# A change to a kernel

A Trainium2 kernel in raw Bass. Each change is traced through the code before it is run; then its result is given, and at the end why.

## The inputs

From the reference program:

~~~python
D_MODEL = 1024
BATCH = 1
SEQ = 512
DEPTH = 2
N_A_LAYERS = DEPTH // 2
N_B_LAYERS = DEPTH - N_A_LAYERS
D_FF = 2816
RWKV_HEAD = 64
RWKV_HEADS = D_MODEL // RWKV_HEAD
LORA_DECAY = 64
LORA_AAA = 64
LORA_GATE = 160
RWKV_LN_EPS = 64e-5
N_SHIFT_MIX = 6
DIFF_HEAD = 64
DIFF_HEADS = D_MODEL // (2 * DIFF_HEAD)
DIFF_V_HEAD = 2 * DIFF_HEAD
Q_BLOCK = 128
NORM_EPS = 1e-6
SUBLN_EPS = 1e-5
DEPTH_2 = 1
GRID_W = 64
CTX_LEN = 256
MLA_HEADS = 8
MLA_NOPE = 64
MLA_ROPE = 32
MLA_V = 64
Q_LORA = 256
KV_LORA = 128
MLA_WIDTH = MLA_HEADS * MLA_V
NA_HEADS = 8
NA_DIM = 64
NA_KR = 8
NA_KC = 16
NA_WIDTH = NA_HEADS * NA_DIM
ROPE_THETA = 10000.0
EPS = 1e-6
KV_SPLITS = (KV_LORA, MLA_ROPE, NA_WIDTH, NA_WIDTH)
Q_SPLITS = (Q_LORA, MLA_WIDTH, NA_WIDTH, NA_WIDTH, D_MODEL, D_MODEL)
KV_COLS = KV_LORA + MLA_ROPE + 2 * NA_WIDTH
IN_WIDTH = KV_COLS + Q_LORA + MLA_WIDTH + 2 * NA_WIDTH + 2 * D_MODEL
_drawn_inputs = setup_inputs
def setup_inputs(seed=0):
    out = dict(first_inputs(seed))
    for name, value in second_inputs(seed + 1).items():
        if name != "x":
            out[name + "_2"] = value
    return out
def setup_inputs(seed=0):
    import zlib
    import numpy as np
    out = dict(_drawn_inputs(seed))
    spreads = {}
    factors = {'ffn_norm': 3.217,
     'mix_norm': 4.511,
     'rwkv_w1': 8.0,
     'rwkv_w2': 8.0,
     'rwkv_a0': 4.823,
     'rwkv_k_k': 64.0,
     'rwkv_k_a': 8.0,
     'rwkv_ln_g': 53.89,
     'rwkv_ln_b': 50.595,
     'kv_norm': 6.767,
     'k_norm': 8.0,
     'diff_q_norm': 8.0,
     'diff_subln': 64.0,
     'ctx_2': 7.004,
     'c_ctx_2': 2.956,
     'b_mod_2': 8.0,
     'norm_g_2': 8.0,
     'g_cq_2': 8.0,
     'w_uq_2': 6.849,
     'g_ckv_2': 8.0,
     'rpb_2': 64.0}
    for name, (base, spread) in spreads.items():
        noise = np.random.default_rng([zlib.crc32(name.encode()), seed]).standard_normal(out[name].shape)
        drawn = base * np.exp(spread * noise) if base else spread * noise
        out[name] = __import__('jax').numpy.asarray(drawn.astype(out[name].dtype))
    for name, factor in factors.items():
        out[name] = (out[name] * factor).astype(out[name].dtype)
    return out
~~~

## The kernel

This version passes the check below. Parts that the changes do not touch are left out, as marked.

~~~python
import math
from contextlib import ExitStack
import numpy as np
import concourse.bass as bass
from concourse import mybir
F32 = mybir.dt.float32
F32R = mybir.dt.float32r
ALU = mybir.AluOpType
ACT = mybir.ActivationFunctionType
AX_X = mybir.AxisListType.X
P = 128
C = 1024
KC = C // P
T = 512
# ... lines 15 to 31 left out
RAW, CONV, AHEAD = 4, 3, 2
# ... lines 33 to 49 left out
    def at(self, key):
        return self.sem, self.count[key]
    def by(self, key):
        self.made += self.step
        assert self.count[key] == self.made, (key, self.count[key], self.made)
        return self.sem, self.step
# ... lines 56 to 60 left out
    def by(self):
        self.made += 1
        return self.sem, 1
# ... lines 64 to 80 left out
def program(nc, I, K, out):
    with ExitStack() as ctx:
        def sb(name, shape, dt=F32, on=None):
            return (on or ctx).enter_context(nc.sbuf_tensor(name, shape, dt))
        def signal(name, keys=(), step=1):
            return Signal(ctx.enter_context(nc.semaphore(name)), keys, step)
        def steps(name):
            return Steps(ctx.enter_context(nc.semaphore(name)))
        units, layer = [], {}
# ... lines 90 to 103 left out
        def dense(w, step=512, c0=0, c1=None, **kw):
            c1 = c1 or w.shape[1]
            return plan(w.shape[0], [([columns(w, c, min(c + step, c1))], min(step, c1 - c))
                                     for c in range(c0, c1, step)], **kw)
        FFN_PARTS = ((0, KF // 2 + 1), (KF // 2 + 1, KF))
        FFN_AT = (("ffn00", 0, 0), ("ffn01", 0, 1), ("ffn10", 1, 0), ("ffn11", 1, 1))
        def ffn_plan(name, l, s):
            w_in, w_out = I["ffn_w_in"][l, s], I["ffn_w_out"][l, s]
            for part, (f0, f1) in enumerate(FFN_PARTS):
                layer[name, "up", part] = plan(
                    C, [([columns(w_in, f * P, (f + 2) * P), columns(w_in, F + f * P, F + (f + 2) * P)], 512)
                        for f in range(f0, f1, 2)])
                layer[name, "down", part] = dense(w_out[f0 * P:f1 * P, :])
        w_in2, w_ukv, w_uq = I["w_in_2"][0], I["w_ukv_2"][0], I["w_uq_2"][0]
        span, at = {}, 0
        for n, w in (("ckv", 128), ("kr", 32), ("kb", 512), ("vb", 512), ("cq", 256), ("za", 512),
                     ("qb", 512), ("zb", 512), ("ga", 1024), ("gb", 1024)):
# ... lines 121 to 129 stand in the diff
        for m in range(KC):
            for n in ("w2", "a2", "g2"):
                layer[n, m] = dense(I[f"rwkv_{n}"][0], c0=m * P, c1=m * P + P, direct=True, nk=1,
                                    base=64 if n == "a2" else 0)
            layer["v", m] = pair_plan(2, m)
            if m < MOD_BLOCKS:
                layer["mod", m] = plan(C, [([columns(I["w_mod_2"][0], m * T, (m + 1) * T)], T)], direct=True)
            if m + 1 < KC:
                layer["r", m + 1] = pair_plan(0, m + 1)
        layer["rwkv_o"] = dense(I["rwkv_w_o"][0])
        ffn_plan(*FFN_AT[1])
        layer["kv"] = dense(I["w_kv"])
        layer["keys"], layer["values"] = layer["kv"][0:2], layer["kv"][2:4]
        ffn_plan(*FFN_AT[2])
        layer["q"] = dense(I["diff_w_q"][0])
        layer["diff_o"] = dense(I["diff_w_o"][0])
        ffn_plan(*FFN_AT[3])
        layer["ckv"] = plan(C, [([columns(w_in2, 0, 160)], 160)])
        layer["uk"] = dense(w_ukv)
# ... lines 149 to 169 left out
        jobs, block_jobs, emptied = [], {}, {}
        evac_a, evac_d = signal("banks_emptied_act"), signal("banks_emptied_dve")
# ... lines 172 to 177 left out
        def add_jobs(stage, bi, by, n, extras=0, paired=False, width=T):
            ids, fresh = [], {}
            for i in range(n + extras):
                col, opens = 0, True
                if paired and i >= n and (i - n) % 2:
                    b, col, opens = jobs[-1]["bank"], CTX, False
                else:
                    b = take_bank()
                who = by[i] if isinstance(by, (list, tuple)) else by
                jobs.append(dict(bank=b, col=col, opens=opens, i=i % n if i >= n else i, extra=i >= n, by=who,
                                 before=bank_jobs.get(b, []) if opens else [], paired=paired and i >= n))
                ids.append(len(jobs) - 1)
                fresh.setdefault(b, []).append(ids[-1])
                (evac_a if who == "act" else evac_d).expect(ids[-1])
            bank_jobs.update(fresh)
            block_jobs[stage, bi] = ids
            return ids
        def emptied_at(j):
            return (evac_a if jobs[j]["by"] == "act" else evac_d).at(j)
        def add_dense(stage, by, n=None, **kw):
# ... lines 198 to 206 left out
        def done_at(stage, bi, i):
            return dense_done.at(("job", block_jobs[stage, bi][i]))
        def ready_at(stage, k):
            return emptied_at(block_jobs[stage, k // 4][k % 4])
        def last_of(stage, k, nk=2):
            return dense_done.at(("unit", layer[stage][-1][k // nk]))
# ... lines 213 to 223 left out
        op_hi, op_lo = signal("operand_hi_made"), signal("operand_lo_made")
# ... lines 225 to 240 left out
        def feed_plan(name, tiles=KC):
# ... lines 242 to 244 left out
        def operand_plan(name, tiles=KC):
# ... lines 246 to 256 left out
        def ffn_signals(name, fed):
            for part, (f0, f1) in enumerate(FFN_PARTS):
                for bi in range((f1 - f0) // 2):
                    add_jobs_of(name, part, bi)
                for bi, ids in enumerate(layer[name, "down", part]):
                    made = add_jobs((name, "down", part), bi, "dve", 4)
# ... lines 263 to 272 left out
        def add_jobs_of(name, part, bi):
            made = add_jobs((name, "up", part), bi, "dve", 4)
            block_done(made, layer[name, "up", part][bi])
        add_jobs("in", 0, "dve", 4)
        add_jobs("in", 1, "dve", 4)
        feed_plan("in")
        operand_plan("ffn00")
        rms_plan("ffn00")
# ... lines 281 to 292 stand in the diff
            return ((["lora"] if half == 0 else []) + ["decay", "norm", "keys", "terms", "pairs"]
                    + [(s, lv) for lv in range(5) for s in "xd"] + ["refine", "full", "w", "gh", "z"]
                    + [("s", c) for c in ((1, 2, 3) if half == 0 else (0, 1, 2))] + ["out", "var", "y"])
        def wkv_uses(half):
            use = [("lw", "act", "za"), ("la", "act", "a"), ("lg", "act", "g")] if half == 0 else []
            use += [("kk", "dve", "n2"), ("mq0", "dve", "mq0"), ("mq1", "dve", "mq1"), ("bx0", "dve", "sd0"),
# ... lines 299 to 308 left out
        def step_of(use):
            if use in ("lw", "la", "lg"):
                return "lora"
# ... lines 312 to 412 left out
        for job in add_jobs("q_spread", 0, "dve", KC - HEAD_TAIL):
# ... lines 414 to 536 left out
        ps = ctx.enter_context(nc.psum_tensor("banks", [P, 8, T], F32))
# ... lines 538 to 567 left out
        def vec(name, k=0):
            return vecs[:, column[name] + k:column[name] + k + 1]
# ... lines 570 to 578 left out
        with ExitStack() as ph:
            rkv = [sb(n, [P, KC, T], on=ph) for n in ("mixed_r", "k", "mixed_v")]
            lora = [sb(n, [P, T], on=ph) for n in ("lora_w_a", "lora_g", "lora_g_rest")]
# ... lines 582 to 586 left out
            with ExitStack() as ph2:
                h_shift = sb("h_shifted", [P, KC, T + 1], on=ph2)
                dx = sb("dx", [P, KC, T], on=ph2)
                mixed = sb("mixed", [P, 4, T], on=ph2)
            with ExitStack() as ph2:
                carry = sb("state_carried", [P, 2, P], on=ph2)
# ... lines 593 to 665 left out
        joined = lambda a: a.rearrange("p q t -> p (q t)")
        chunks = lambda a: a.rearrange("p (c t) -> p c t", t=CHUNK)
        blocks = lambda a: a.rearrange("p (b t) -> p b t", t=P)
# ... lines 669 to 674 stand in the diff
                    self.t = [x[:, 4 * lane + i // 2, (i % 2) * HT:(i % 2 + 1) * HT] for i in range(8)]
                    self.ar, self.bt, self.kt = ar_[:, lane], bk_[:, lane, 0], bk_[:, lane, 1]
                    self.av, self.w, self.mq, self.nq = av_[:, lane], blocks(op_raw[:, 0, 4 * lane]), mq_[:, lane], nq_[:, lane]
# ... lines 678 to 698 left out
        wkv_ready, carry_clear = signal("wkv_constants", [0]), signal("carry_clear", [0])
# ... lines 700 to 715 left out
        def pe_program(pe):
# ... lines 717 to 719 left out
            def dense_pass(stage, operand, ready, natural=False, spans=None, extra=None, extra_ready=None, hook=None):
                for bi, ids in enumerate(layer[stage]):
                    width, made = units[ids[0]]["width"], block_jobs[stage, bi]
                    for ui, uid in enumerate(ids):
                        u = units[uid]
                        pe.wait_ge(*weights_lo.at(uid))
                        for j in made:
                            job = jobs[j]
                            c0, m = spans[job["i"]] if spans else (job["i"] * P, P)
                            hi, lo = extra if job["extra"] else operand
                            for kk in range(u["nk"]):
                                k = u["k0"] + kk
                                first, last = k == 0, uid == ids[-1] and kk == u["nk"] - 1
                                if bi == 0 and job["i"] == 0:
                                    pe.wait_ge(*(extra_ready if job["extra"] else ready)(k))
                                if first:
                                    for before in job["before"]:
                                        pe.wait_ge(*emptied_at(before))
                                xh, xl = hi[:, k], lo[:, k]
                                wh, wl = (ring[:, u["slot"], kk] for ring in (ring_hi, ring_lo))
                                if natural:
                                    o = ps[:, job["bank"], 0:width]
                                    wh, wl = wh[:, 0:width], wl[:, 0:width]
                                    xh, xl = xh[:, c0:c0 + m], xl[:, c0:c0 + m]
                                    terms = ((xh, wh), (xh, wl), (xl, wh))
                                else:
                                    n = xh.shape[1]
                                    o = ps[0:m, job["bank"], job["col"]:job["col"] + n]
                                    wh, wl = wh[:, c0:c0 + m], wl[:, c0:c0 + m]
                                    terms = ((wh, xh), (wh, xl), (wl, xh))
                                skip = dict(skip_group_check=True) if job["paired"] else {}
                                for t, (l, r) in enumerate(terms):
                                    mm = nc.tensor.matmul(o, l, r, start=first and t == 0 and job["opens"],
                                                          stop=last and t == 2, **skip)
                            if uid == ids[-1]:
                                mm.then_inc(*dense_done.by(("job", j)))
                            elif j == made[-1]:
                                mm.then_inc(*dense_done.by(("unit", uid)))
                        if hook:
                            hook(bi, ui)
            def rms_pass(name, fed, free, tiles=KC, w=T):
                pe.wait_ge(*summed.at((fed, tiles - 1)))
# ... lines 762 to 806 left out
                    mm = nc.tensor.transpose(ps[:, jobs[job]["bank"], tb * P:(tb + 1) * P],
                                             x_rows[:, tb, k * P:(k + 1) * P], ident[:, :])
                mm.then_inc(*x_turned.by(k))
            ffn("ffn00", "in", vectors_ready.at(0))
            pe.wait_ge(*summed.at(("ffn00", KC - 1)))
# ... lines 812 to 817 stand in the diff
                    pe.wait_ge(*arrived[u["ring"]].at(uid))
                    for kk in range(u["nk"]):
                        k = u["k0"] + kk
                        pe.wait_ge(*mixed_made.at((n, k)))
                        for i, c0, c1, p0 in outs:
                            job = jobs[block_jobs["lora", 0][i]]
                            if k == 0:
# ... lines 825 to 833 stand in the diff
            pe.wait_ge(*x_spilled.at(0))
            def between(kind, n, k):
                if kind == "turn":
                    pe.wait_ge(*fill_act.at(("row", n)))
# ... lines 838 to 840 left out
                elif kind == "mod":
                    uid = layer["mod", n][0][k // 2]
                    pe.wait_ge(*arrived[units[uid]["ring"]].at(uid))
# ... lines 844 to 846 left out
                    mm = nc.tensor.matmul(ps[0:2, MISC_BANK], sc[:, k], ring_raw[:, units[uid]["ring"], k % 2, :],
# ... lines 848 to 850 left out
                else:
                    uid = layer[kind, n][0][0]
                    if k == 0:
                        pe.wait_ge(*arrived[units[uid]["ring"]].at(uid))
                        if n == 0:
                            pe.wait_ge(*mixed_made.at((kind, KC - 1)))
# ... lines 857 to 864 left out
            for place, (lane, m, half, step) in enumerate(WKV_ORDER):
# ... lines 866 to 873 left out
                def at(event):
                    return m, half, event
# ... lines 876 to 898 left out
                elif step == "decay":
                    b = bank("kk")
                    pe.wait_ge(*by_act.at(at("sq")))
                    nc.tensor.matmul(ps[:, b, 0:HT], headsum[:, :], L.t[7], start=True,
                                     stop=True).then_inc(*by_pe.by(at("kk")))
# ... lines 904 to 1098 left out
                        mm = nc.tensor.matmul(ps[e * HEAD:(e + 1) * HEAD, jobs[job]["bank"], tb * P:(tb + 1) * P],
                                              head_cols[:, i, tb, e:e + 1].broadcast_to([P, HEAD]), ident[:, :],
                                              start=True, stop=True)
# ... lines 1102 to 1237 left out
                        mm = nc.tensor.transpose(ps[:, jobs[job]["bank"], tb * P:(tb + 1) * P],
                                                 o_all[:, tb, k * P:(k + 1) * P], ident[:, :])
# ... lines 1240 to 1253 left out
                    mm = nc.tensor.transpose(ps[:, jobs[job]["bank"], tb * P:(tb + 1) * P],
                                             normed[:, k, tb * P:(tb + 1) * P], ident[:, :])
                mm.then_inc(*out_turned.by(k))
        def act_program(act):
# ... lines 1258 to 1261 left out
            def convert(uid):
                while made[0] < min(len(units), uid + 1 + AHEAD):
                    i = made[0]
                    u = units[i]
                    made[0] += 1
                    if u["direct"]:
                        continue
                    p, n, w = u["part"], u["nk"], u["width"]
                    act.wait_ge(*arrived[u["ring"]].at(i))
                    if u["conv"] >= CONV:
                        act.wait_ge(*dense_done.at(("unit", converted[u["conv"] - CONV])))
                    nc.scalar.activation(ring_hi[0:p, u["slot"], 0:n, 0:w], ring_raw[0:p, u["ring"], 0:n, 0:w],
                                         ACT.Copy).then_inc(*weights_hi.by(i))
# ... lines 1275 to 1285 left out
            def put_hi(name, k, dst, src, ready, free=None, scale=None):
                act.wait_ge(*ready)
                if free:
                    act.wait_ge(*free)
                kw = {} if scale is None else dict(scale=scale)
                nc.scalar.activation(dst, src, ACT.Copy, **kw).then_inc(*op_hi.by((name, k)))
# ... lines 1292 to 1301 left out
            def ffn(name, new_root, hidden_free, fed, side=None):
                for part, (f0, f1) in enumerate(FFN_PARTS):
                    for bi, ids in enumerate(layer[name, "up", part]):
# ... lines 1305 to 1313 left out
                        for i in range(2):
                            f, at = f0 + 2 * bi + i, 2 * bi + i
                            act.wait_ge(*gate_made.at((name, f)))
                            if part:
                                act.wait_ge(*last_of((name, "down", 0), at))
                            elif hidden_free:
                                act.wait_ge(*hidden_free(at))
                            nc.scalar.activation(hidden[name][0][:, at], hidden[name][2][:, (2 * bi + i) % 3, 2],
                                                 ACT.Copy).then_inc(*hidden_hi.by((name, f)))
# ... lines 1323 to 1349 left out
            for k in range(KC):
                if k == 2:
                    convert(0)
                square("in", k, x[:, k], ready_at("in", k), None)
                put_hi("ffn00", k, op[0][:, k], x[:, k], ready_at("in", k), scale=vec("ffn_norm", k))
            for j, n in enumerate(("c_2", "c_ctx_2")):
                silu = nc.scalar.activation(sc[:, :, j], vecs[:, column[n]:column[n] + KC], ACT.Silu)
            silu.then_inc(*sc_ready.by(0))
# ... lines 1358 to 1363 stand in the diff
                    convert(uid)
                act.wait_ge(*lora_done.at((n, KC - 1)))
# ... lines 1366 to 1380 stand in the diff
                for kind, n in FILL_ACT.get(place, ()):
                    act.wait_ge(*fill_pe.at(("mod" if kind == "row" else kind, n, KC - 1)))
                    if kind == "r":
                        if n >= 2:
                            act.wait_ge(*done_in(lane_dve, n - 2, 1, "bonus0"))
                        nc.scalar.activation(op_raw[:, 1, n % 2], ps[:, MISC_BANK], ACT.Copy).then_inc(*fill_act.by(("r", n)))
                    elif kind == "v":
                        nc.scalar.activation(v_[:, n % 2], ps[:, MISC_BANK], ACT.Copy).then_inc(*fill_act.by(("v", n)))
                    else:
                        nc.scalar.activation(row[:, :], ps[0:2, MISC_BANK], ACT.Copy).then_inc(*fill_act.by(("row", n)))
# ... lines 1391 to 1395 left out
                def at(event):
                    return m, half, event
                if step == "lora":
# ... lines 1399 to 1401 left out
                    nc.scalar.activation(L.lwt, ps[:, bank("lw")], ACT.Sigmoid,
                                         bias=vec("rwkv_w0", m)).then_inc(*by_act.by(at("za")))
                    act.wait_ge(*by_pe.at(at("la")))
                    nc.scalar.activation(L.at, ps[:, bank("la")], ACT.Sigmoid,
                                         bias=vec("rwkv_a0", m)).then_inc(*by_act.by(at("a")))
                    act.wait_ge(*by_pe.at(at("lg")))
                    nc.scalar.activation(L.gt, ps[:, bank("lg")], ACT.Copy).then_inc(*by_act.by(at("g")))
                elif step == "decay":
                    if tiles_free:
                        act.wait_ge(*tiles_free)
                    nc.scalar.activation(L.t[7], L.k, ACT.Square,
                                         scale=vec("rwkv_k_k", m)).then_inc(*by_act.by(at("sq")))
# ... lines 1414 to 1422 left out
                elif step == "pairs":
                    act.wait_ge(*by_pool.at(at("mi")))
                    nc.scalar.activation(L.mh, L.mq[:, :, 0, :], ACT.Copy).then_inc(*by_act.by(at("mh")))
                elif step[0] == "x" and step[1]:
# ... lines 1427 to 1434 left out
                    else:
                        nc.scalar.activation((L.bn, L.kn, L.vn)[lv - 2], blocks(ps[:, b, 0:HT]),
                                             ACT.Copy).then_inc(*by_act.by(at(f"tr{lv}")))
                elif step[0] == "d":
                    lv = step[1]
                    act.wait_ge(*by_pe.at(at(f"i{lv}")))
                    nc.scalar.activation(L.inv, blocks(ps[:, bank(f"i{lv}")]), ACT.Copy).then_inc(*by_act.by(at(f"ii{lv}")))
                    nc.scalar.activation(L.inv_t, blocks(ps[:, bank(f"t{lv}")]), ACT.Copy).then_inc(*by_act.by(at(f"it{lv}")))
                elif step == "full":
                    act.wait_ge(*by_pe.at(at("full")))
                    nc.scalar.activation(L.full, blocks(ps[:, bank("full")]), ACT.Copy).then_inc(*by_act.by(at("full")))
                elif step == "w":
                    act.wait_ge(*by_pe.at(at("w")))
                    nc.scalar.activation(L.w, blocks(ps[:, bank("w")]), ACT.Copy).then_inc(*by_act.by(at("w")))
# ... lines 1449 to 1455 left out
                elif step == "y":
                    act.wait_ge(*by_pe.at(at("yt")))
                    nc.scalar.activation(L.t[5], ps[:, bank("yt"), 0:HT], ACT.Identity, scale=vec("rwkv_ln_g", m),
                                         bias=vec("rwkv_ln_b", m)).then_inc(*by_act.by(at("yl")))
# ... lines 1460 to 1681 left out
            for k in range(KC):
                job = block_jobs["out", k // 4][k % 4]
                if jobs[job]["by"] == "act":
                    act.wait_ge(*out_turned.at(k))
                    nc.scalar.activation(o_rows[:, :, k * P:(k + 1) * P],
                                         ps[:, jobs[job]["bank"]].rearrange("p (b c) -> p b c", c=P),
                                         ACT.Copy).then_inc(*evac_a.by(job))
        def dve_program(dve):
# ... lines 1690 to 1693 left out
            def convert(uid):
                while made[0] < min(len(units), uid + 1 + AHEAD):
                    i = made[0]
                    u = units[i]
                    made[0] += 1
                    if u["direct"]:
                        continue
                    p, n, w = u["part"], u["nk"], u["width"]
                    dve.wait_ge(*weights_hi.at(i))
                    nc.vector.tensor_tensor(ring_lo[0:p, u["slot"], 0:n, 0:w], ring_raw[0:p, u["ring"], 0:n, 0:w],
                                            f32(ring_hi[0:p, u["slot"], 0:n, 0:w]),
                                            ALU.subtract).then_inc(*weights_lo.by(i))
# ... lines 1706 to 1709 left out
            def add_square(name, k, free=None, w=T):
# ... lines 1711 to 1715 left out
                else:
                    dve.wait_ge(*summed.at((name, k - 1)))
                    nc.vector.tensor_tensor(sq_sum[:, 0:w], sq_sum[:, 0:w], sq[:, k % 2, 0:w],
                                            ALU.add).then_inc(*summed.by((name, k)))
            def put_lo(name, k, pair, src, scale=None):
                hi, lo = pair
                dve.wait_ge(*op_hi.at((name, k)))
                if scale is None:
                    nc.vector.tensor_tensor(lo, src, f32(hi), ALU.subtract).then_inc(*op_lo.by((name, k)))
                else:
                    nc.vector.scalar_tensor_tensor(out=lo, in0=src, scalar=scale, in1=f32(hi), op0=ALU.mult,
                                                   op1=ALU.subtract).then_inc(*op_lo.by((name, k)))
            def op_pair(k):
                return op[0][:, k], op[1][:, k]
# ... lines 1730 to 1735 left out
            def ffn(name, rms_name, fed, x_before, new_root=True, side=None):
                for part, (f0, f1) in enumerate(FFN_PARTS):
                    for bi, ids in enumerate(layer[name, "up", part]):
# ... lines 1739 to 1745 left out
                        for i, job in enumerate(block_jobs[(name, "up", part), bi]):
                            dve.wait_ge(*done_at((name, "up", part), bi, i))
                            nc.vector.tensor_tensor(tmp[:, (2 * bi + i % 2) % 3, i // 2], ps[:, jobs[job]["bank"]],
                                                    rstd[:, :], ALU.mult).then_inc(*evac_d.by(job))
# ... lines 1750 to 1762 left out
                    for bi, ids in enumerate(layer[name, "down", part]):
                        for uid in ids:
                            convert(uid)
                        for i, job in enumerate(block_jobs[(name, "down", part), bi]):
                            k = 4 * bi + i
                            dve.wait_ge(*done_at((name, "down", part), bi, i))
# ... lines 1769 to 1773 left out
                            nc.vector.scalar_tensor_tensor(out=x[:, k], in0=ps[:, jobs[job]["bank"]], scalar=0.5,
                                                           in1=x[:, k], op0=ALU.mult,
                                                           op1=ALU.add).then_inc(*evac_d.by(job))
# ... lines 1777 to 1794 left out
            for k in range(KC):
                job = block_jobs["in", k // 4][k % 4]
                if k == 2:
                    convert(0)
                dve.wait_ge(*x_turned.at(k))
                nc.vector.tensor_copy(x[:, k], ps[:, jobs[job]["bank"]]).then_inc(*evac_d.by(job))
                add_square("in", k)
                put_lo("ffn00", k, op_pair(k), x[:, k], vec("ffn_norm", k))
            ffn("ffn00", "ffn00", lambda k: add_square("ffn00", k, rms_sum.at("ffn00")),
                lambda k: (ready_at("in", k), op_hi.at(("ffn00", k))))
            h = h_shift
            inverse_columns("mix")
# ... lines 1807 to 1813 stand in the diff
                    dve.wait_ge(*dve_own.now())
# ... lines 1815 to 1846 stand in the diff
            dve.wait_ge(*x_spilled.at(0))
            dve.wait_ge(*masks_in.last())
            dve.wait_ge(*carry_clear.at(0))
            nb, ng = column["b_mod_2"], column["norm_g_2"]
            for place, (lane, m, half, step) in enumerate(WKV_ORDER):
                for kind, i in FILL_DVE.get(place, ()):
                    n = 4 * i
                    dve.wait_ge(*fill_pe.at(("turn", i, 0)))
                    nc.vector.tensor_tensor(mod[:, n:n + 4, :], ps[:, MISC_BANK, 0:8].rearrange("p (i j) -> p i j", j=2),
                                            vecs[:, nb + n:nb + n + 4].unsqueeze(2).broadcast_to([P, 4, 2]),
                                            ALU.add).then_inc(*fill_dve.by(("mod", i)))
# ... lines 1858 to 1863 left out
                def at(event):
                    return m, half, event
# ... lines 1866 to 1874 left out
                elif step == "decay":
# ... lines 1876 to 1878 left out
                    nc.vector.tensor_tensor_scan(L.t[1], run[:, :], lw_t, 0.0, ALU.mult,
                                                 ALU.add).then_inc(*by_dve.by(at("cs")))
                    dve.wait_ge(*by_dve.at(at("cs")))
                    nc.vector.tensor_tensor(L.t[6], L.t[1], lw_t, ALU.subtract).then_inc(*by_dve.by(at("cl")))
                    dve.wait_ge(*by_pe.at(at("kk")))
                    nc.vector.tensor_scalar(L.t[7], ps[:, bank("kk"), 0:HT], 1e-24, None,
                                            ALU.max).then_inc(*by_dve.by(at("n2")))
# ... lines 1886 to 1888 left out
                elif step == "keys":
# ... lines 1890 to 1895 left out
                    nc.vector.scalar_tensor_tensor(out=L.t[5], in0=L.k, scalar=vec("rwkv_k_k", m), in1=L.t[7],
                                                   op0=ALU.mult, op1=ALU.mult).then_inc(*by_dve.by(at("kk")))
                    dve.wait_ge(*by_act.at(at("ea")))
                    dve.wait_ge(*by_dve.at(at("kk")))
# ... lines 1900 to 1930 left out
                elif step == "refine":
                    dve.wait_ge(*by_pe.at(at("rx")))
                    nc.vector.scalar_tensor_tensor(out=L.xm, in0=blocks(ps[:, bank("rx")]), scalar=-1.0,
                                                   in1=f32(two_ident).unsqueeze(1).broadcast_to([P, 4, P]), op0=ALU.mult,
                                                   op1=ALU.add).then_inc(*by_dve.by(at("rx")))
# ... lines 1936 to 1956 left out
                elif step == "z":
                    dve.wait_ge(*by_pe.at(at("z")))
                    nc.vector.tensor_tensor(blocks(L.t[3]), blocks(ps[:, bank("z"), 0:HT]), L.ar[:, :, 1, :],
                                            ALU.add).then_inc(*by_dve.by(at("z")))
# ... lines 1961 to 2015 left out
                                nc.vector.tensor_tensor(x[:, k], ps[:, jobs[job]["bank"]], x[:, k],
                                                        ALU.add).then_inc(*evac_d.by(job))
# ... lines 2018 to 2043 left out
                    nc.vector.tensor_tensor(kT[:, 4 * bi + i], ps[:, jobs[job]["bank"]], rstd[:, :],
                                            ALU.mult).then_inc(*evac_d.by(job))
# ... lines 2046 to 2054 left out
                                nc.vector.tensor_scalar(V[:, i, bi * T:(bi + 1) * T], ps[:, jobs[job]["bank"]],
                                                        rcol[:, i:i + 1], None, ALU.mult).then_inc(*evac_d.by(job))
# ... lines 2057 to 2062 left out
                                nc.vector.tensor_scalar(V[:, i, bi * T:(bi + 1) * T], ps[:, jobs[job]["bank"]],
                                                        rcol[:, i:i + 1], None, ALU.mult).then_inc(*evac_d.by(job))
# ... lines 2065 to 2096 left out
                    nc.vector.tensor_tensor(q[:, 4 * bi + i], ps[:, jobs[job]["bank"]], rstd[:, :],
                                            ALU.mult).then_inc(*evac_d.by(job))
# ... lines 2099 to 2199 left out
                nc.vector.tensor_copy(dst, ps[p, j["bank"], j["col"]:j["col"] + w]).then_inc(*evac_d.by(job))
# ... lines 2201 to 2216 left out
            nc.vector.tensor_tensor(ka[rows, 0, 0:T], ka[rows, 0, 0:T], o_mla[rows, 1, :],
                                    ALU.add).then_inc(*kr_done.by("x"))
# ... lines 2219 to 2229 left out
            for bi, ids in enumerate(layer["uq"]):
                for uid in ids:
                    convert(uid)
                for hd in range(4 * bi, 4 * bi + 4):
# ... lines 2234 to 2239 left out
                    nc.vector.tensor_tensor(qa[:, hd], qa[:, hd], s, ALU.add).then_inc(*q_done.by(hd))
            def attention(name, o_all, scale):
                turned_ = probs[name][1]
                for hd, lane, s in ATTN_ORDER:
# ... lines 2244 to 2246 left out
                    if s == 0 and name == "na":
# ... lines 2248 to 2251 left out
                        nc.vector.tensor_tensor(ps[:, A], ps[:, A],
                                                bias[:, lane, e0:e0 + NA_KR, :].rearrange("p e c -> p (e c)"),
                                                ALU.add).then_inc(*own.by((name, "bias", hd, tb)))
# ... lines 2255 to 2282 left out
            for z in "ab":
                convert_all("z" + z)
                for k, job in enumerate(block_jobs["turn_z" + z, 0]):
                    dve.wait_ge(*gate_turned.at((z, k)))
                    dve.wait_ge(*ready_at("z" + z, k))
                    if k >= 2:
                        dve.wait_ge(*op_lo.at(("gated_" + z, k - 2)))
                    nc.vector.tensor_tensor(gtmp[:, k % 2], ps[:, jobs[job]["bank"]], z_[:, k],
                                            ALU.mult).then_inc(*evac_d.by(job))
                    put_lo("gated_" + z, k, (gated[0][:, k], gated[1][:, k]), gtmp[:, k % 2])
                convert_all("g" + z)
                for bi, ids in enumerate(layer["w_o" + z]):
                    for uid in ids:
                        convert(uid)
                    for i, job in enumerate(block_jobs["w_o" + z, bi]):
                        k = 4 * bi + i
                        dve.wait_ge(*done_at("w_o" + z, bi, i))
                        dve.wait_ge(*ready_at("g" + z, k))
                        if z == "a":
                            nc.vector.tensor_tensor(y_[:, k], ps[:, jobs[job]["bank"]], g_[:, k],
                                                    ALU.mult).then_inc(*evac_d.by(job))
                        else:
                            nc.vector.tensor_tensor(g_[:, k], ps[:, jobs[job]["bank"]], g_[:, k],
                                                    ALU.mult).then_inc(*evac_d.by(job))
                            dve.wait_ge(*ready_at("w_ob", k))
                            nc.vector.tensor_tensor(y_[:, k], y_[:, k], g_[:, k], ALU.add).then_inc(*yy_made.by(k))
# ... lines 2309 to 2311 left out
            for bi, ids in enumerate(layer["w_out"]):
                for uid in ids:
                    convert(uid)
                for i, job in enumerate(block_jobs["w_out", bi]):
                    k = 4 * bi + i
                    dve.wait_ge(*done_at("w_out", bi, i))
                    nc.vector.scalar_tensor_tensor(out=x[:, k], in0=ps[:, jobs[job]["bank"]],
                                                   scalar=mod[:, 2 * KC + k, 0:1], in1=x[:, k], op0=ALU.mult,
                                                   op1=ALU.add).then_inc(*evac_d.by(job))
# ... lines 2321 to 2325 left out
            for k in range(KC):
                nc.vector.scalar_tensor_tensor(out=normed[:, k], in0=x[:, k], scalar=vec("final_g_2", k),
# ... lines 2328 to 2334 left out
        def pool_program(pool):
            nc.gpsimd.memset(ones[:, :], 1.0)
            for i, v in enumerate(EPS_VALUES):
                last = nc.gpsimd.memset(eps[:, i:i + 1], v)
            last.then_inc(*constants_made.by(0))
            for sem, value in ends["k"]:
                pool.wait_ge(sem, value)
            nc.gpsimd.memset(carry[:, :, :], 0.0).then_inc(*carry_clear.by(0))
            pool.wait_ge(*carry_clear.at(0))
            pool.wait_ge(*wkv_ready.at(0))
            pool.wait_ge(*x_spilled.at(0))
            pool.wait_ge(*masks_in.last())
            i4 = ident[:, :].unsqueeze(1).broadcast_to([P, 4, P])
            for lane, m, half, step in WKV_ORDER:
                L = Lane(lane, m, half)
                by_act, by_dve, by_pool = lane_act[lane], lane_dve[lane], lane_pool[lane]
                def at(event):
                    return m, half, event
                if step == "pairs":
# ... lines 2354 to 2361 left out
                    nc.gpsimd.tensor_tensor(L.mq[:, :, 0, :], L.mq[:, :, 0, :], i4, ALU.add).then_inc(*by_pool.by(at("mi")))
                    pool.wait_ge(*by_dve.at(at("sd1")))
                    nc.gpsimd.tensor_tensor(L.inv, f32(L.inv), i4, ALU.add).then_inc(*by_pool.by(at("inv")))
# ... lines 2365 to 2384 left out
            for hd in range(NA_HEADS):
                s = hd % LANES
                pool.wait_ge(*bias_in[s].at((hd, 1)))
                nc.gpsimd.tensor_tensor(bias[:, s], bias[:, s], wmask[:, :].unsqueeze(1).broadcast_to([P, NA_OFF, GRID_W]),
                                        ALU.add).then_inc(*bias_masked.by(hd))
        def sp_program(sp):
            sent = [0]
            def weights(upto):
                while sent[0] < min(len(units), upto):
                    i = sent[0]
                    u = units[i]
                    sent[0] += 1
                    if i >= RAW:
                        was = units[i - RAW]
                        if was["direct"]:
                            sp.wait_ge(*direct_done[i - RAW])
                        else:
                            sp.wait_ge(*weights_lo.at(i - RAW))
                    n, p, at, p0 = u["nk"], u["part"], 0, u["base"]
                    for piece, view in enumerate(u["views"]):
                        src = view(u["k0"] * P, n * p, p)
                        width = int(np.prod(src.shape[2:]))
                        if n > 2:
                            dst = joined(ring_raw[:, u["ring"]]).rearrange("p (k n) -> p k n", n=width)
                        else:
                            dst = ring_raw[p0:p0 + p, u["ring"], 0:n, at:at + width]
                        if n == 1:
                            dst, src = dst[:, 0], src[:, 0]
                        if len(src.shape) == 3 and n == 1:
                            dst = dst.rearrange("p (a b) -> p a b", b=src.shape[2])
                        nc.sync.dma_start(dst, src).then_inc(*arrived[u["ring"]].by((i, piece)))
                        at += width
# ... lines 2417 to 2430 left out
            def through(stage):
                return layer[stage][-1][-1] + 1
            nc.sync.dma_start(ident[:, :], K["ident"]).then_inc(*consts_in.by(0))
            nc.sync.dma_start(headsum[:, :], K["headsum"]).then_inc(*consts_in.by(1))
            rows = I["x"][0].rearrange("(b p) c -> p b c", p=P)
            for i in range(2):
                nc.sync.dma_start(x_rows[:, :, i * T:(i + 1) * T], rows[:, :, i * T:(i + 1) * T]).then_inc(*x_in[i].by(0))
            sp.wait_ge(*packs_clear.at(0))
# ... lines 2439 to 2448 left out
            weights(through(("ffn00", "down", 1)) + AHEAD)
            for k in range(KC):
                sp.wait_ge(*ready_at(("ffn00", "down", 1), k))
# ... lines 2452 to 2459 stand in the diff
                sp.wait_ge(sem, value)
            nc.sync.dma_start(x[:, :, :], x_kept).then_inc(*x_back.by(0))
            weights(through(("ffn10", "down", 1)) + AHEAD)
            for k in range(KC):
                sp.wait_ge(*ready_at(("ffn10", "down", 1), k))
            nc.sync.dma_start(lam[0:1, 0:4 * HEAD], K["flat_diff_lambda"]).then_inc(*lam_in.by(0))
            nc.sync.dma_start(dist[:, :], K["dist"]).then_inc(*dist_in.by(0))
            weights(through("q") + RAW)
            for sem, value in ends["diff"]:
                sp.wait_ge(sem, value)
            nc.sync.dma_start(c_in[:, :, :], I["ctx_2"][0].rearrange("(b p) c -> p b c", p=P)).then_inc(*ctx_in.by(0))
            weights(through(("ffn11", "down", 1)) + AHEAD)
            for sem, value in ends["ffn11"]:
                sp.wait_ge(sem, value)
            for dst, n in ((cosm, "cos"), (sinm, "sin"), (swap, "swap")):
                nc.sync.dma_start(dst[:, :], K[n]).then_inc(*rope_in.by(n))
            weights(through("uq") + AHEAD)
            for sem, value in ends["mla"]:
                sp.wait_ge(sem, value)
            nc.sync.dma_start(wmask[:, :], K["window"]).then_inc(*window_in.by(0))
            for hd in range(NA_HEADS):
                if hd == LANES:
                    weights(through("qb") + AHEAD)
                if hd >= LANES:
                    sp.wait_ge(*lane_dve[hd % LANES].at(("na", "bias", hd - LANES, TB - 1)))
                for parity in range(2):
                    nc.sync.dma_start(bias[parity * GRID_W:(parity + 1) * GRID_W, hd % LANES],
                                      I["rpb_2"][hd, :, 1 - parity:1 - parity + NA_OFF, :]).then_inc(
                                          *bias_in[hd % LANES].by((hd, parity)))
            weights(len(units))
            for i in range(2):
                for k in range(4 * i, 4 * i + 4):
                    sp.wait_ge(*ready_at("out", k))
                nc.sync.dma_start(out[0].rearrange("(b p) c -> p b c", p=P)[:, :, i * T:(i + 1) * T],
                                  o_rows[:, :, i * T:(i + 1) * T]).then_inc(*stored.by(i))
            sp.wait_ge(*stored.last())
# ... lines 2496 to 2540 left out
    t.update(cos=cos, sin=sin, swap=swap)
# ... lines 2542 to 2578 left out
~~~

## The check

Each version is built for the chip and then run in the instruction-level simulator with its race detector on. The run must end, and the outputs must be finite and agree with the reference within bounds. A version can fail by a data race, a semaphore race, a deadlock, NaN or inf, wrong values, a read of memory that it has not written, or a refusal by the build. The simulator fills memory that was never written with NaN and refuses most reads of bytes that still belong to an earlier tile.

## Change 1, to the kernel above

~~~diff
--- before.py
+++ after.py
@@ -121,9 +121,9 @@
             span[n] = (at, at + w)
             at += w
         ffn_plan(*FFN_AT[0])
+        layer["k"] = dense(I["rwkv_w_rkv"][0, 1])
         for n in ("w1", "a1", "g1"):
             layer[n] = dense(I[f"rwkv_{n}"][0], direct=True)
-        layer["k"] = dense(I["rwkv_w_rkv"][0, 1])
         def pair_plan(s, m):
             return plan(C, [([columns(I["rwkv_w_rkv"][0, s], m * P, m * P + P)], P)], direct=True, nk=KC)
         layer["r", 0] = pair_plan(0, 0)
@@ -281,12 +281,13 @@
         ffn_signals("ffn00", True)
         feed_plan("ffn00")
         column_plan("mix")
-        MIXES = ("w1", "a1", "g1", "k", "r", "v")
-        mixed_made = signal("mixed_made", [(n, k) for n in MIXES for k in range(KC)])
-        lora_done = signal("lora_done", [(n, k) for n in MIXES[:3] for k in range(KC)])
-        add_jobs("lora", 0, "act", 4)
+        MIXES = (("k", range(KC)), ("w1", range(KC)), ("a1", range(KC)), ("g1", range(4)), ("r", range(KC)),
+                 ("g1", range(4, KC)), ("v", range(KC)))
+        mixed_made = signal("mixed_made", [(n, k) for n, tiles in MIXES for k in tiles])
+        lora_done = signal("lora_done", [(n, k) for n in ("w1", "a1", "g1") for k in range(KC)])
         operand_plan("k")
         add_dense("k", "act")
+        add_jobs("lora", 0, "act", 4)
         close("k")
         LORA2 = ("w2", "a2", "g2")
         def wkv_steps(half):
@@ -669,6 +670,10 @@
         heads_ = lambda a: a.rearrange("p (q n) -> p q n", n=HEAD)
         two_ident = op[1][:, 2, 0:P]
         LAM_INIT = 0.8 - 0.6 * math.exp(-0.3 * 1)
+        def mix_at(n, k):
+            if n in ("w1", "r"):
+                return rkv[0][:, k]
+            return rkv[2][:, k] if n in ("a1", "v") else mixed[:, k % 4]
         class Lane:
             def __init__(self, lane, m, half):
                 if lane < 2:
@@ -812,6 +817,7 @@
             column_sums("mix", [((sq_sum,), T)], rms_root.at("ffn00"))
             pe.wait_ge(*rms_inv.at("mix"))
             spread("mix", 0)
+            dense_pass("k", op, lambda k: op_lo.at(("k", k)))
             for n, outs in (("w1", ((0, 0, 64, 0),)), ("a1", ((1, 0, 64, 64),)), ("g1", ((2, 0, 128, 0), (3, 128, 160, 0)))):
                 for uid in layer[n][0]:
                     u = units[uid]
@@ -825,9 +831,8 @@
                                 for before in job["before"]:
                                     pe.wait_ge(*emptied_at(before))
                             mm = nc.tensor.matmul(ps[p0:p0 + c1 - c0, job["bank"]], ring_raw[:, u["ring"], kk, c0:c1],
-                                                  mixed[:, k % 4], start=k == 0, stop=k == KC - 1)
+                                                  mix_at(n, k), start=k == 0, stop=k == KC - 1)
                         mm.then_inc(*lora_done.by((n, k)))
-            dense_pass("k", op, lambda k: op_lo.at(("k", k)))
             fence("k")
             pe.wait_ge(*wkv_ready.at(0))
             pe.wait_ge(*masks_in.last())
@@ -1358,6 +1363,19 @@
             ffn("ffn00", summed.at(("in", KC - 1)), None,
                 lambda k: square("ffn00", k, x[:, k], ready_x("ffn00", k), summed.at(("in", KC - 1))))
             root_columns("mix")
+            def mix_hi(k):
+                put_hi("k", k, op[0][:, k], mixed[:, k % 4], mixed_made.at(("k", k)), last_of(("ffn00", "up", 1), k))
+            for k in range(2):
+                mix_hi(k)
+            for bi, ids in enumerate(layer["k"]):
+                for ui, uid in enumerate(ids):
+                    if bi == 0 and ui < 3:
+                        for k in (2 * ui + 2, 2 * ui + 3):
+                            mix_hi(k)
+                    convert(uid)
+                for i, job in enumerate(block_jobs["k", bi]):
+                    act.wait_ge(*done_at("k", bi, i))
+                    nc.scalar.activation(rkv[1][:, 4 * bi + i], ps[:, jobs[job]["bank"]], ACT.Copy).then_inc(*evac_a.by(job))
             for n, outs in (("w1", ((0, 0, 64, lora[0], ACT.Tanh),)), ("a1", ((1, 64, 128, lora[0], ACT.Copy),)),
                             ("g1", ((2, 0, 128, lora[1], ACT.Sigmoid), (3, 0, 32, lora[2], ACT.Sigmoid)))):
                 for uid in layer[n][0]:
@@ -1366,15 +1384,6 @@
                 for i, p0, p1, dst, func in outs:
                     job = block_jobs["lora", 0][i]
                     nc.scalar.activation(dst[p0:p1, :], ps[p0:p1, jobs[job]["bank"]], func).then_inc(*evac_a.by(job))
-            for k in range(KC):
-                put_hi("k", k, op[0][:, k], mixed[:, k % 4], mixed_made.at(("k", k)),
-                       last_of(("ffn00", "up", 1), k))
-            for bi, ids in enumerate(layer["k"]):
-                for uid in ids:
-                    convert(uid)
-                for i, job in enumerate(block_jobs["k", bi]):
-                    act.wait_ge(*done_at("k", bi, i))
-                    nc.scalar.activation(rkv[1][:, 4 * bi + i], ps[:, jobs[job]["bank"]], ACT.Copy).then_inc(*evac_a.by(job))
             fence("k")
             act.wait_ge(*x_spilled.at(0))
             for place, (lane, m, half, step) in enumerate(WKV_ORDER):
@@ -1807,7 +1816,7 @@
             nc.vector.memset(h[:, :, 0:1], 0.0).then_inc(*dve_own.by())
             dve.wait_ge(*rms_spread.at("mix"))
             def mix(n, which, k):
-                if n == "w1":
+                if n == "k":
                     dve.wait_ge(*ready_at(("ffn00", "down", 1), k))
                     nc.vector.scalar_tensor_tensor(out=h[:, k, 1:T + 1], in0=x[:, k], scalar=vec("mix_norm", k),
                                                    in1=ps[:, MISC_BANK], op0=ALU.mult, op1=ALU.mult).then_inc(*dve_own.by())
@@ -1815,32 +1824,33 @@
                     nc.vector.tensor_tensor(dx[:, k], h[:, k, 0:T], h[:, k, 1:T + 1],
                                             ALU.subtract).then_inc(*dve_own.by())
                     dve.wait_ge(*dve_own.now())
-                at = MIXES.index(n) * KC + k - 4
-                if at >= 0:
-                    was = MIXES[at // KC], at % KC
-                    dve.wait_ge(*(lora_done if was[0] in MIXES[:3] else op_hi).at(was))
-                nc.vector.scalar_tensor_tensor(out=mixed[:, k % 4], in0=dx[:, k], scalar=vec("rwkv_mu", which * KC + k),
+                    if k >= 4:
+                        dve.wait_ge(*op_hi.at(("k", k - 4)))
+                elif n == "g1":
+                    dve.wait_ge(*(op_hi.at(("k", k + 4)) if k < 4 else lora_done.at(("g1", k - 4))))
+                elif n in ("r", "v"):
+                    dve.wait_ge(*lora_done.at(("w1" if n == "r" else "a1", KC - 1)))
+                nc.vector.scalar_tensor_tensor(out=mix_at(n, k), in0=dx[:, k], scalar=vec("rwkv_mu", which * KC + k),
                                                in1=h[:, k, 1:T + 1], op0=ALU.mult,
                                                op1=ALU.add).then_inc(*mixed_made.by((n, k)))
-            def mix_lo(n, k):
-                dve.wait_ge(*mixed_made.at((n, k)))
-                put_lo(n, k, op_pair(k), mixed[:, k % 4])
-            for n, which in (("w1", 3), ("a1", 4), ("g1", 5)):
-                for uid in layer[n][0]:
+            def mix_k(k):
+                mix("k", 1, k)
+                dve.wait_ge(*mixed_made.at(("k", k)))
+                put_lo("k", k, op_pair(k), mixed[:, k % 4])
+            for k in range(2):
+                mix_k(k)
+            for bi, ids in enumerate(layer["k"]):
+                for ui, uid in enumerate(ids):
+                    if bi == 0 and ui < 3:
+                        for k in (2 * ui + 2, 2 * ui + 3):
+                            mix_k(k)
                     convert(uid)
-                    for kk in range(units[uid]["nk"]):
-                        mix(n, which, units[uid]["k0"] + kk)
-            for k in range(KC):
-                mix("k", 1, k)
-                mix_lo("k", k)
-            for bi, ids in enumerate(layer["k"]):
-                n, which = (("r", 0), ("v", 2))[bi]
-                for ui, uid in enumerate(ids):
-                    convert(uid)
-                    for k in (2 * ui, 2 * ui + 1):
-                        nc.vector.scalar_tensor_tensor(out=rkv[which][:, k], in0=dx[:, k],
-                                                       scalar=vec("rwkv_mu", which * KC + k), in1=h[:, k, 1:T + 1],
-                                                       op0=ALU.mult, op1=ALU.add).then_inc(*mixed_made.by((n, k)))
+                    if bi:
+                        for k in (2 * ui, 2 * ui + 1):
+                            mix("w1", 3, k)
+            for n, tiles in MIXES[2:]:
+                for k in tiles:
+                    mix(n, {"a1": 4, "g1": 5, "r": 0, "v": 2}[n], k)
             fence("k")
             nc.vector.tensor_scalar(two_ident, ident[:, :], 2.0, None, ALU.mult).then_inc(*wkv_ready.by(0))
             dve.wait_ge(*wkv_ready.at(0))
@@ -2452,8 +2462,8 @@
             for dst, n in ((masks, "masks"), (seed, "seed"), (level, "level")):
                 nc.sync.dma_start(dst[:, :, :], K[n].rearrange("p (a b) -> p a b", b=P)).then_inc(*masks_in.by(n))
             nc.sync.dma_start(run[:, :], K["run"]).then_inc(*masks_in.by("run"))
-            weights(through("g1"))
-            sp.wait_ge(*mixed_made.at(("w1", KC - 1)))
+            weights(through("k"))
+            sp.wait_ge(*mixed_made.at(("k", KC - 1)))
             nc.sync.dma_start(x_kept, x[:, :, :]).then_inc(*x_spilled.by(0))
             weights(through(("v", KC - 1)) + AHEAD)
             for sem, value in ends["wkv"]:
~~~

### Trace

**Step 1, the hunks in order.**
- Unit plan: the `k` units now come before `w1`, `a1`, `g1`, which changes uid order.
- Signals: `MIXES` becomes pairs of name and tiles. `mixed_made` and `lora_done` are rebuilt, and `add_jobs("lora")` moves after `add_dense("k")`, so PSUM banks and the `evac_a` order change.
- `mix_at`: `w1` and `r` use `rkv[0]`, `a1` and `v` use `rkv[2]`, and `k` and `g1` use `mixed[:, k % 4]`.
- PE: the `k` pass moves ahead of the lora matmuls, whose moving operand is now `mix_at(n, k)`.
- ACT: the `k` operand, weights and evacuation now precede the lora evacuations.
- DVE: `mix` gets new waits, `mix_k` is new, `r` and `v` go through `mix`, and the old loops go.
- SP: `weights(through("k"))`, then a wait on `mixed_made` at `("k", 7)`, then the spill of `x`.

**Step 2, signal orders.** `by` asserts that counts rise in plan order. The plan for `mixed_made` is k 1–8, w1 9–16, a1 17–24, g1 tiles 0–3 25–28, r 29–36, g1 tiles 4–7 37–40, v 41–48. DVE issues `mix_k(0..7)`, then `w1` tiles 0,1 / 2,3 / 4,5 / 6,7 in block 1, then walks `MIXES[2:]`: the same order. `lora_done` is w1, a1, g1 on PE, as planned. `evac_a` expects the `k` jobs, then lora; ACT does the same. The asserts hold.

**Step 3, does the interleaved `k` pass deadlock?** Number its units 0–7, four per block with two k-tiles each.
- First trip: `mix_k(0)` and `mix_k(1)` need no weights. At ui=0, tiles 2,3 are made and `convert(0)` reaches unit 2. ACT's wait there is for a unit three places back, in ffn00.
- Middle trip: at ui=1, tile 4 waits `op_hi.at(("k", 0))`, issued earlier by ACT. `convert(1)` reaches unit 3, whose slot needs PE done with unit 0. PE needs only operand tiles 0,1, both made.
- At ui=2, tiles 6,7 precede `convert(2)`, which needs unit 1, hence tiles 2,3.
- Last: `convert(5)` has already reached unit 7, and `convert(7)` only passes direct units.

SP's unit 7 waits `weights_lo` of unit 3, made at ui=1, and `mixed_made` of k7 comes at ui=2. No cycle appears.

**Step 4, do lora and the removed converts stall?** PE enters `w1` after `k`. DVE makes the `w1` tiles during block 1 without waiting on lora. `a1` goes to a separate buffer, and g1 tiles 0–3 wait only `op_hi` of k4–k7. `r` waits `lora_done` of w1 7, and g1 tile 4 waits `lora_done` of g1 0, whose mix is earlier in DVE order. `v` waits a1 7. The raw ring advances from `k` units by `weights_lo`, then by `direct_done`, whose definition is left out. DVE no longer calls `convert` for the lora units, but those are direct and `continue` skips them later. Progress is complete.

**Step 5, buffer reuse.** Are `w1` bytes in `rkv[0]` overwritten by `r` too early? `dve.wait_ge(*lora_done.at(("w1" if n == "r" else "a1", KC - 1)))` covers all eight tiles, because the Trainium skill's TensorE page says matmuls complete in program order. For `mixed`, k4 waits `op_hi` of k0; DVE's own `put_lo` read of the slot precedes on the same engine, and the `dve.wait_ge(*dve_own.now())` in k4's mix, on an increment issued after that read, covers it; the VectorE page says that queue is strict FIFO with a drain before the next op. g1 tile 0 waits `op_hi` of k4, and g1 tile 4 waits `lora_done` of g1 0. Each reuse is ordered.

**Step 6, operands and space.** `rkv` and `mixed` are both default `F32` tensors with the same `[P, T]` slice, so the matmul types do not change. Nothing is allocated. Each `mix_at` read on PE follows the wait `mixed_made.at((n, k))`. Older bytes under `rkv`: `w1` starts after all eight `ready_at(("ffn00", "down", 1), k)` waits, hence after the ffn00 matmuls.

**Step 7, PSUM.** `take_bank` is left out, but each opening job waits `emptied_at(before)`. The lora jobs need `k` evacuations, which ACT issues before its first lora wait. No bank cycle appears in the printed lines.

**Step 8, the phase end.** Which last action of the phase does `ends["k"]` cover? Pool does

`for sem, value in ends["k"]` … `nc.gpsimd.memset(carry[:, :, :], 0.0)`

before any wait on `wkv_ready`. `carry` is the first tensor of the second `ph2` stack, where `h_shift` was the first of the closed one. Released stack space is most likely reused at the same base, so `carry` (2·128·4 = 1024 bytes) would lie on `h_shift[:, 0, 0:256]`. Every mix of tile 0 reads `h[:, 0, 1:T + 1]`, which includes those bytes.

Before the change, `v` tile 0 was mixed at bi=1, ui=0, ahead of `convert` at ui=1, which produced unit 7's `weights_lo`. The last `k` evacuation therefore proved that `v` tile 0 had finished. That link is removed.

Now the DVE tail is g1 tiles 4–7, then v 0–7. The last ACT evacuation of the phase, lora job 3, follows `lora_done` of g1 7, hence `mixed_made` at count 40. The `v` mixes are counts 41–48, and no `k` or lora evacuation depends on them. The last `op_lo` is also earlier on DVE.

**Step 9, does anything else order Pool behind `v`?** `wkv_ready` is incremented by DVE after its fence and all mixes, but Pool waits on it only after the memset. `x_spilled` also comes later, and follows only k7. PE and ACT may not rescue the case, because Pool waits only on `ends["k"]`. The body of `close` is left out. `close("k")` takes no argument naming `mixed_made`, and the printed `signal` helper keeps no list. If `ends` holds evacuation or dense counts, Pool's write and DVE's read of `h_shift[:, 0]` are unordered. If it holds every signal's count, 48 on `mixed_made` closes it.

**Step 10, other engines at that border.** PE waits `wkv_ready`, so its lane work follows the mixes. ACT's first `decay` write goes into `x`, after `x_spilled`, and its lora step waits on PE. Pool's `carry` is the one exposed write.

**Step 11, weighing.** Counts, slots, ring progress and the lora buffers hold. The open place is Pool's `carry` memset against the `v` mixes, which moved behind every evacuation of the phase. The values would probably be right in time, but a race detector judges order. The deciding line of `close` is unseen, so a pass stays quite possible. The forecast is a data race on the old `h_shift` bytes.

Verdict before the run: it fails with a data race (chance of passing: 44 in 100).

### Result

The version failed with a data race.

~~~text
RaceCondition: Single-core race (core 0)
WRITE(state_carried) without proper synchronization with prior op READ(h_shifted) which is DVE instruction #280, but this WRITE is only synchronized with DVE instructions through #279.
Prior Instruction I-5739 : DVE TensorScalarPtr wait:S[lora_done]>=16 out=[dt.float32@mixed_v_set:[[4096, 128], [1, 512]]] in=[dt.float32@dx_set:[[4096, 128], [1, 512]], dt.float32@vectors_set+64:[[256, 128], [1, 1]], dt.float32@h_shifted_set+1:[[4104, 128], [1, 512]]] op0=AluOpType.mult reverse0=False op1=AluOpType.add reverse1=False apply_transpose=False is_tensor_scalar_addr=False is_scalar_tensor_tensor=True is_tensor_tensor_scan=False negate_second_output=False  update:S[mixed_made]++1
Current Instruction I-11042 :  PL Memset wait:S[banks_emptied_dve]>=68 out=[dt.float32@state_carried_set:[[256, 128], [1, 256]]] mode=Const constant=0  update:S[carry_clear]++1
~~~

## Trying a fix

Step 8 found this: the `carry` memset (`state_carried`) is ordered through DVE #279 only, while #280, whose `lora_done` >= 16 marks `v` tile 0, reads `h_shifted`. Pool must wait for all 48 `mixed_made` counts before the memset; steps 9 and 10 leave no other exposed write.

~~~diff
--- before.py
+++ after.py
@@ -2350,4 +2350,5 @@
             for sem, value in ends["k"]:
                 pool.wait_ge(sem, value)
+            pool.wait_ge(*mixed_made.at(("v", KC - 1)))
             nc.gpsimd.memset(carry[:, :, :], 0.0).then_inc(*carry_clear.by(0))
             pool.wait_ge(*carry_clear.at(0))
~~~

Count 48 is the last of `mixed_made`, so no later increment can disturb the wait, and it orders the memset behind every read of `h_shifted`. The `v` mixes wait on PE's `lora_done` and nothing from Pool, so no cycle forms; DVE waits on `carry_clear` only afterwards. PE lane work follows `wkv_ready`. The remaining risk is a fault in the later phase, such as a left-out wait that relied on the old order, which this race hid. Chance of passing: 88 in 100.

The patched version passed the check.

The run confirms that the added wait orders the memset behind the `v` mixes; the patched version was not run on a chip. It cures the fault and keeps the new order of the mixes, but gives up overlap of the memset with later `v` mixes. The instruction numbers in the cause come from the message; step 8 found the overlap and the missing order. The cause's "must wait for all 48" is too strong: if `carry` starts at the base of `h_shift`, as its place in the stack suggests, it lies within tile 0's columns, and 41 suffices. "Marks `v` tile 0" is also off: every `v` mix waits for 16; the addresses give the tile.

## Why change 1 failed

What decides the case is that two accesses to shared bytes, at least one of them a write, fail when no order holds between them, even when their timing would keep them apart. The rule comes from the check and the message, and the Trainium skill's architecture page calls unsynced concurrent access to the same memory a real hazard. Before the change, the last `k` unit's `weights_lo` came behind `v` tile 0 in DVE order, so the final `k` evacuations covered that read.

The trace in hindsight. The forecast was right. Steps 8 and 9 decided it and hold in what matters: `carry` over `h_shift[:, 0]`, and a last evacuation that proves only `mixed_made` 40 while `v` begins at 41. Some details are off. Step 8 says that the read includes all the bytes of columns 0–255, but it begins at column 1. Step 5 cites the VectorE page for "strict FIFO", which is the TensorE page's wording, and for a drain before every next op, where the VectorE page adds that a next op which is not held starts earlier. Neither moves the verdict.

Step 8 took the reuse of the base as likely, and step 9 left the contents of `ends` open because `close` is left out. The message settles both as far as the race needs, though it prints no base address: it names the overlap and shows how far the waits reach. Step 7 rested on the unseen `take_bank`, and step 4 on the unseen `direct_done`; the patched version's pass finds no fault there under this check. Step 11's remark that values would probably be right was not tested.

To carry over. When a reordering moves the last reads of a buffer behind the evacuations that used to prove them finished, check every engine that first writes the released bytes and confirm that its wait covers those reads.
